# A change to a kernel

A Trainium2 kernel in raw Bass. Each change is traced through the code before it is run; then its result is given, and at the end why.

## The inputs

From the reference program:

~~~python
D_MODEL = 1024
BATCH = 1
SEQ = 512
DEPTH = 1
DEC_BATCH = 8
DEC_SEQ = 1
PAST_LEN = 4096
PAGE_SIZE = 128
PLE_DIM = 256
N_HEADS = 16
QK_NOPE = 64
QK_ROPE = 32
V_HEAD = 64
Q_LORA = 384
KV_LORA = 256
ROPE_THETA = 10000.0
ATTN_SCALE = (QK_NOPE + QK_ROPE) ** -0.5
Q_BLOCK = 128
C_CONV = 512
CONV_WIDTH = 31
CONV_STATE = CONV_WIDTH - 1
N_GROUPS = 4
EXPERTS_PER_GROUP = 8
N_EXPERTS = N_GROUPS * EXPERTS_PER_GROUP
TOP_K = 2
D_EXPERT = 256
MOE_BLOCK = 128
DN_ALPHA = (2 * DEPTH) ** 0.25
DN_BETA = (8 * DEPTH) ** -0.25
LN_EPS = 1e-5
RMS_EPS = 1e-6
NEG_INF = -1e30
OFF_KV = Q_LORA
OFF_KR = OFF_KV + KV_LORA
OFF_CONV = OFF_KR + QK_ROPE
OFF_GA = OFF_CONV + 2 * C_CONV
OFF_GB = OFF_GA + D_MODEL
D_IN = OFF_GB + D_MODEL
IN_OFFSETS = (OFF_KV, OFF_KR, OFF_CONV, OFF_GA, OFF_GB)
kernel_name = "hybrid_conv_mla_hiermoe_deepnorm_step"
~~~

The reference program's inputs, by name, type and shape:

~~~text
x_prompt: float32 [1, 512, 1024]
x_sample: float32 [8, 1, 1024]
cache_ckv: float32 [1, 320, 128, 256]
cache_krope: float32 [1, 320, 128, 32]
state_conv: float32 [1, 8, 30, 512]
page_table: int32 [8, 32]
p_prompt: float32 [1, 1, 512, 256]
p_sample: float32 [1, 8, 1, 256]
w_in: float32 [1, 1024, 3744]
q_norm_g: float32 [1, 384]
w_uq: float32 [1, 384, 1536]
kv_norm_g: float32 [1, 256]
w_uk: float32 [1, 256, 16, 64]
w_uv: float32 [1, 256, 16, 64]
w_o_attn: float32 [1, 1024, 1024]
w_dw: float32 [1, 31, 512]
b_dw: float32 [1, 512]
conv_ln_g: float32 [1, 512]
conv_ln_b: float32 [1, 512]
w_pw2: float32 [1, 512, 1024]
w_out: float32 [1, 1024, 1024]
ln1_g: float32 [1, 1024]
ln1_b: float32 [1, 1024]
w_group: float32 [1, 1024, 4]
w_router: float32 [1, 1024, 32]
w_gate: float32 [1, 32, 1024, 256]
w_up: float32 [1, 32, 1024, 256]
w_down: float32 [1, 32, 256, 1024]
ln2_g: float32 [1, 1024]
ln2_b: float32 [1, 1024]
w_ple_gate: float32 [1, 1024, 1024]
w_ple_proj: float32 [1, 256, 1024]
ple_norm_g: float32 [1, 1024]
~~~

## The kernel

This version passes the check below. Parts that the changes do not touch are left out, as marked.

~~~python
from contextlib import ExitStack
import numpy as np
import concourse.bass as bass
from concourse import mybir
F32 = mybir.dt.float32
I32 = mybir.dt.int32
U32 = mybir.dt.uint32
ALU = mybir.AluOpType
ACT = mybir.ActivationFunctionType
AX = mybir.AxisListType
P = 128
D = 1024
NPR = 512
NS = 8
T = NPR + NS
TH = T // 2
KD = D // P
QL, KVL, ROPE, NOPE, VH = 384, 256, 32, 64, 64
KQ, KKV = QL // P, KVL // P
KR = (KVL + ROPE) // 3
HEADS = 16
PAIRS = HEADS // 2
CC = 512
KC = CC // P
CW = 31
NA = KKV + 1 + KQ + 2 * KC
B_CKV, B_KR, B_CQ, B_CA, B_CB = 0, KKV, KKV + 1, KKV + 1 + KQ, KKV + 1 + KQ + KC
PAIRW = 2 * KQ * P + 2 * KKV * P + 2 * KVL
PAGE, NPAGES = 128, 32
NPOOL = 5 * NS * NPAGES // 4
NEXP, NGRP, EPG, DE = 32, 4, 8, 256
CAP = 64
EPAIRS = NEXP // 2
OVB = 2 * T // CAP
SLOTS = (NEXP + OVB) * CAP
EW = KD * 2 * DE + 2 * D
TILES = 5
ROWS = [P, P, P, P, NS]
N_NRM, LN_STEPS, RND, FD = 10, 10, 13, 8
CONV_STEPS = KC * CW
N_INI = 6
R_EXP, R_EXP2, R_RANK, R_SLOT, R_STEPS = 12, 19, 29, 51, 57
H_X2, H_PLE, H_STEPS, HA_STEPS = 10, 11, 14, 6
SCALE = float((NOPE + ROPE) ** -0.5)
ALPHA = float(2.0 ** 0.25)
LN_EPS, RMS_EPS = 1e-5, 1e-6
BIG = 3.0e38
NEG = -1e30
CI, C1, CU, CM = 0, 128, 256, 384
CTHR = CM + 512
CGID = CTHR + 8
CEID = CGID + 32
CEB = CEID + 32
CM8 = CEB + 32
CTOK = CM8 + 16
CVAL = CTOK + 5
CBLK = CVAL + 5
CSEL = CBLK + 16
NCON = CSEL + 32
VQG, VKG, VBD, VLG, VLB, VDW = 0, 3, 5, 9, 13, 17
NVEC = VDW + KC * CW
A_MIX = 0
A_OT = 4160
A_XT = 8320
A_HT = 12480
A_SIGB = A_HT + B_CA * T
A_EXT = A_HT + NA * T
A_EXS = A_EXT + KC * (CW - 1 + NPR)
A_ACC = A_EXS + KC * NS * CW
A_TMP = A_ACC + KC * T + 80
A_PAIR = A_TMP + 3 * T + 8
A_QT = A_PAIR + 2 * PAIRW
A_KT = A_QT + 4 * T
A_V = A_KT + 4 * NPR
A_P = A_V + 2 * NPR
A_PT = A_P + 2 * 1280
A_KRING = A_PT + 2 * 2048
A_RQ = A_KRING + 2 * 3072
A_SML = A_RQ + T
A_END1 = A_SML + 2053
A_RC = A_PT + 80
A_RS = A_RC + T
A_ERING = A_PAIR
A_SG = A_ERING + 2 * 20 * P
A_S = A_SG + T
A_WUV = A_S + 4104
A_PC = A_WUV + 2048
A_PTS = A_PC + 512
A_OLAT = A_PTS + 512
A_OLT = A_OLAT + 256
A_WO = A_OLT + 512
A_WBIG = A_EXT
A_RT = A_WBIG + 8192
A_X1 = A_RT + 2048
A_LN = A_X1 + TILES * D
A_RW = A_LN + 2048
A_X1T = A_RW + 288
A_W0 = A_X1T + 1024
A_W1 = A_OT
A_XG = A_MIX
A_XGT = A_XG + 2048
A_HS = A_XGT + 1024
A_HTS = A_HS + 512
assert A_HTS + 256 <= A_OT
A_Y = A_W1 + 2 * EW
A_PLT = A_Y + 2048
assert A_PLT + 2 * T <= A_EXT
A_ROWS = A_LN
A_WPP = A_W1
A_PG = A_X1T
A_F = A_W0
ARENA = max(A_END1, A_W0 + 2 * EW)
def decoder_layer(nc, a, o):
    ctx = ExitStack()
    with ctx:
        def sb(name, shape, dt=F32):
            return ctx.enter_context(nc.sbuf_tensor(name, shape, dt))
        def sem(name):
            return ctx.enter_context(nc.semaphore(name))
        arena = sb("arena", [P, ARENA])
        ps = ctx.enter_context(nc.psum_tensor("ps", [P, 8, 512], F32))
        def at(off, n):
            return arena[:, off:off + n]
# ... lines 124 to 126 left out
        eps = sb("eps", [P, 2])
        ident, ones, utri, maskw = con[:, CI:CI + P], con[:, C1:C1 + P], con[:, CU:CU + P], con[:, CM:CM + 512]
# ... lines 129 to 141 left out
        def take(n):
            small[0] += n
            return at(small[0] - n, n)
# ... lines 145 to 157 left out
        POFF = [0, 128, 384, 768]
# ... lines 159 to 162 left out
        def sqc(c):
            return at(A_S + c * T, T)
# ... lines 165 to 171 left out
        S = at(A_S, 4104)
# ... lines 173 to 188 left out
        wpp = at(A_WPP, 2 * D).rearrange("p (k n) -> p k n", k=2)
        x1 = at(A_X1, TILES * D).rearrange("p (t n) -> p t n", t=TILES)
        lnr = at(A_LN, 2 * D).rearrange("p (t n) -> p t n", t=2)
        rw = at(A_RW, KD * 36).rearrange("p (k n) -> p k n", k=KD)
        x1T = at(A_X1T, KD * P).rearrange("p (k n) -> p k n", k=KD)
        plT = at(A_PLT, 2 * T).rearrange("p (k t) -> p k t", k=2)
        bst = sb("bst", [P, 2, 6])
        mv = sb("mv", [P, 2])
        rstd = sb("rstd", [P, 2])
        rt = [A_RT]
        def route(n, dt=F32):
            rt[0] += n
            v = at(rt[0] - n, n)
            return v if dt == F32 else v.bitcast(dt)
        def by_tile(n, dt=F32):
            return route(TILES * n, dt).rearrange("p (t n) -> p t n", t=TILES)
        L = by_tile(40)
        gv, gi, ev, ei = by_tile(8), by_tile(8, U32), by_tile(8), by_tile(8, U32)
        gf = route(TILES)
# ... lines 208 to 214 left out
        gates = sb("gates", [P, 2, TILES])
# ... lines 216 to 222 left out
        wx = [at(A_W0, 2 * EW).rearrange("p (x n) -> p x n", x=2), at(A_W1, 2 * EW).rearrange("p (x n) -> p x n", x=2)]
        xg = at(A_XG, 2 * D).rearrange("p (s n) -> p s n", s=2)
        xgT = at(A_XGT, KD * P).rearrange("p (k n) -> p k n", k=KD)
        sgE = at(A_HS, 256)
        hs = at(A_HS + 256, 256)
        htT = at(A_HTS, 256).rearrange("p (c n) -> p c n", c=2)
        yb = at(A_Y, 2 * D).rearrange("p (s n) -> p s n", s=2)
        ln2r = at(A_ROWS, 2 * D).rearrange("p (t n) -> p t n", t=2)
        pgr = at(A_PG, D)
        fb = at(A_F, 10 * D).rearrange("p (s n) -> p s n", s=10)
        fbT = at(A_F + 9 * D, D).rearrange("p (k n) -> p k n", k=KD)
        zeros = at(A_MIX, D)
        x1d = nc.dram_tensor("x1_scratch", (T, D), F32, kind="Internal").ap()
        ybd = nc.dram_tensor("y_scratch", (SLOTS, D), F32, kind="Internal").ap()
        tokd = nc.dram_tensor("token_of_slot", (SLOTS, 1), F32, kind="Internal").ap()
        s_con = sem("s_con")
        s_x = sem("s_x")
        s_w1 = [sem("s_w1a"), sem("s_w1b")]
        s_ini = sem("s_ini")
# ... lines 242 to 307 left out
        s_yz = sem("s_yz")
        s_tk = sem("s_tk")
        s_tl = sem("s_tl")
        s_out = sem("s_out")
        s_wx = [[sem("s_w00"), sem("s_w01")], [sem("s_w10"), sem("s_w11")]]
        s_plw = sem("s_plw")
        s_plg = sem("s_plg")
        s_gt = [[sem("s_gt00"), sem("s_gt01")], [sem("s_gt10"), sem("s_gt11")]]
        s_h = sem("s_h")
        s_hd = sem("s_hd")
        s_hsc = sem("s_hsc")
        s_yo = [sem("s_yoa"), sem("s_yob")]
        s_own = sem("s_own")
        class Moe:
            def __init__(self, n):
                self.ic = sem(n + "ic")
                self.xg = [sem(n + "xga"), sem(n + "xgb")]
                self.xt = sem(n + "xt")
                self.xa = sem(n + "xa")
                self.xd = sem(n + "xd")
# ... lines 328 to 338 left out
        def kpage(s, j):
            return kring[0:KR, s, j * 3 * P:(j + 1) * 3 * P]
        def vpage(s, j):
            return kring[:, s, j * KVL:(j + 1) * KVL]
        def overflow(eng, blocks, body):
            with eng.Fori(0, OVB // 4) as i:
                for s in range(2):
                    with eng.If(blocks > 4 * i + 2 * s):
                        body(EPAIRS + 2 * i + s, s, EPAIRS // 2 + i)
        block = ctx.enter_context(nc.Block())
        @block.sync
        def _(sp):
# ... lines 351 to 384 left out
            def k_pages(r, g, s):
                sp.load(numbers, pages[0:1, bass.ds(8 * (16 * r + g), 4)])
                for j in range(4):
                    pg = sp.snap(numbers[j], min_val=0, max_val=NPOOL - 1)
                    sp.dma_start(kpage(s, j), a["kT"][bass.ds(pg, 1)].rearrange("a p n -> (a p) n")).then_inc(s_k[s], 16)
            def v_pages(r, g, s):
                sp.load(numbers, pages[0:1, bass.ds(8 * (16 * r + g), 4)])
                for j in range(4):
                    pg = sp.snap(numbers[j], min_val=0, max_val=NPOOL - 1)
                    sp.dma_start(vpage(s, j), a["vc"][bass.ds(pg, 1)].rearrange("a p n -> (a p) n")).then_inc(s_k[s], 16)
# ... lines 395 to 430 left out
            sp.wait_ge(s_mt, KD)
            sp.dma_start(x1[:, 0:4], a["x"][0:NPR].rearrange("(t p) n -> p t n", p=P)).then_inc(s_wb, 16)
            sp.dma_start(x1[0:NS, 4], a["x"][NPR:T]).then_inc(s_wb, 16)
            sp.dma_start(lnr[:], a["lnrows"][:, 0:2]).then_inc(s_wb, 16)
            for x in range(2):
# ... lines 436 to 438 left out
            for t in range(TILES):
                sp.wait_ge(s_fd, FD * (t + 1))
                sp.dma_start(x1d[t * P:t * P + ROWS[t]], x1[0:ROWS[t], t]).then_inc(s_x1, 16)
            sp.wait_ge(s_f, TILES)
            sp.dma_start(wbig[:], a["w_plg"]).then_inc(s_plg, 16)
            sp.dma_start(plT[:], a["plT"]).then_inc(s_plw, 16)
            sp.dma_start(ln2r[:], a["lnrows"][:, 2:4]).then_inc(s_plw, 16)
            sp.wait_ge(s_r, R_STEPS)
            sp.dma_start(pgr[:], a["lnrows"][:, 4]).then_inc(s_plw, 16)
            with sp.Fori(1, EPAIRS // 2) as i:
                for s in range(2):
# ... lines 450 to 455 left out
            def weights(p, s, n):
                sp.wait_ge(moe.y, p - 1)
                sp.sem_inc(s_own, 1)
                for x in range(2):
                    e = sp.value_load(ovi[0:1, bass.ds(2 * (p - EPAIRS) + x, 1)], min_val=0, max_val=NEXP - 1)
                    sp.dma_start(wx[s][:, x], a["wexp"][bass.ds(e, 1)].rearrange("a p n -> (a p) n")
                                 ).then_inc(s_wx[s][x], 16)
            overflow(sp, blocks, weights)
            sp.wait_ge(s_ovr, 1)
            sp.dma_start(wpp[:], a["w_plp"]).then_inc(s_plw, 16)
            for t in range(TILES):
                sp.wait_ge(s_hd, H_STEPS * (t + 1))
                sp.dma_start(o["y"][t * P:t * P + ROWS[t]], fb[0:ROWS[t], 6 + t % 2]).then_inc(s_yo[t % 2], 16)
            sp.wait_ge(s_yo[0], 48)
            sp.wait_ge(s_yo[1], 32)
            sp.wait_ge(s_out, 64)
        @block.tensor
        def _(pe):
            mm = nc.tensor.matmul
            tr = nc.tensor.transpose
            pe.wait_ge(s_x, 32)
            def a_block(b, s, n):
                pe.wait_ge(s_w1[s], 16 * n)
                if not (isinstance(b, int) and b < 2):
                    pe.wait_ge(s_ht, b - 1)
                for k in range(KD):
                    for h in range(2):
                        x = mm(ps[:, 2 * s + h, 0:TH], w1[:, s, k], xT[:, k, h * TH:(h + 1) * TH],
                               start=(k == 0), stop=(k == KD - 1))
                x.then_inc(s_ha, 1)
# ... lines 486 to 502 left out
            WQ, WK, WV, WL = 0, 2 * KQ * P, 2 * KQ * P + KKV * P, 2 * KQ * P + 2 * KKV * P
# ... lines 504 to 519 left out
            def gen_kv(p, s):
                pe.wait_ge(s_ga, 4 * p + 1)
                pe.wait_ge(s_gd, 6 * p + 2)
                for c in range(KKV):
                    mm(ps[:, 0, :], pw[:, s, WK + c * P:WK + (c + 1) * P], hT[:, B_CKV + c, 0:NPR],
                       start=(c == 0), stop=(c == KKV - 1))
                for j in range(4):
                    for c in range(KKV):
                        y = mm(ps[:, 1, j * P:(j + 1) * P], hT[:, B_CKV + c, j * P:(j + 1) * P],
                               pw[:, s, WV + c * P:WV + (c + 1) * P], start=(c == 0), stop=(c == KKV - 1))
                y.then_inc(s_g, 1)
            def gen_lat(p, s):
                pe.wait_ge(s_ga, 4 * p + 4)
                pe.wait_ge(s_gd, 6 * p + 5)
                for x in range(2):
                    for c in range(KKV):
                        y = mm(ps[:, 0, (2 * x + c) * NS:(2 * x + c + 1) * NS],
                               pw[0:64, s, WL + x * KVL + c * P:WL + x * KVL + (c + 1) * P],
                               qT[0:64, s, x, NPR:T], start=True, stop=True)
                y.then_inc(s_g, 1)
# ... lines 540 to 572 left out
            def values(p, s):
                pe.wait_ge(s_ta, 4 * (p + 1))
                pe.wait_ge(s_td, 4 * (p + 1))
                for j in range(4):
                    for x in range(2):
                        y = mm(ps[64 * x:64 * x + 64, 7, j * P:NPR], vv[:, s, j, 64 * x:64 * x + 64],
                               pT[:, x, j, j * P:NPR], start=(j == 0), stop=(j == 3))
                y.then_inc(s_o, 1)
# ... lines 581 to 658 left out
            def k_new(r):
                pe.wait_ge(s_ske, 1 + 17 * r + 15)
                for bb in range(4):
                    for c in range(3):
                        y = mm(ps[32 * bb:32 * bb + 32, 4, 0:1], qcur[:, c, bb], knew[:, c, bb:bb + 1],
                               start=(c == 0), stop=(c == 2))
                y.then_inc(s_sk, 1)
            def v_new(r):
                pe.wait_ge(s_rnd, RND * r + 11)
                pe.wait_ge(s_pte, 1 + 18 * r)
                tr(ps[0:NS, 6, 0:P], pnm[:, :], ident).then_inc(s_pt, 1)
                pe.wait_ge(s_pte, 1 + 18 * r + 1)
                pe.wait_ge(s_on, 1 + r)
                pe.sem_inc(s_own, 1)
                for bb in range(4):
                    y = mm(ps[32 * bb:32 * bb + 32, 7, 0:KVL], pnT[:, 32 * bb:32 * bb + 32], ckvs[:, :],
                           start=True, stop=False)
                y.then_inc(s_ov, 1)
            def v_turn(r, g):
                s = g % 2
                pe.wait_ge(s_pcx, 17 * r + g + 2)
                if g == 0:
                    pe.wait_ge(s_ske, 1 + 17 * r + 17)
                elif g >= 2:
                    pe.wait_ge(s_pte, 1 + 18 * r + g)
                for u in range(2):
                    y = tr(ps[:, 4 + s, u * P:(u + 1) * P], pc[:, s, u * P:(u + 1) * P], ident)
                y.then_inc(s_pt, 1)
# ... lines 687 to 699 left out
            def o_turn(r):
                pe.wait_ge(s_on, 1 + r + 1)
                for c in range(KKV):
                    y = tr(ps[:, 6, c * P:(c + 1) * P], olat[:, c * P:(c + 1) * P], ident)
                y.then_inc(s_pt, 1)
# ... lines 705 to 736 left out
            def b_block(j, s, n):
                pe.wait_ge(s_wo[s], 16 * n)
                if isinstance(j, int) and j < 2:
                    pe.wait_ge(s_da, 1 + 16)
                    pe.wait_ge(s_dd, 1 + 8)
                else:
                    pe.wait_ge(s_bt, j - 1)
                for k in range(KD):
                    for h in range(2):
                        y = mm(ps[:, 2 * s + h, 0:TH], wo[:, s, k], oT[:, k, h * TH:(h + 1) * TH],
                               start=(k == 0), stop=(k == KD - 1))
                y.then_inc(s_b, 1)
# ... lines 749 to 784 left out
            mm(ps[:, 7, 0:TILES * 32], ones, pf[:, 0:TILES].rearrange("p t e -> p (t e)"), start=False, stop=True)
            mm(ps[:, 7, 256:288], ones, pf[:, TILES], start=True, stop=True).then_inc(s_rp, 1)
            pe.wait_ge(s_tl, 16)
            tr(ps[:, 6, 0:SLOTS // P], tokrow[:, :], ident[0:SLOTS // P, 0:SLOTS // P]).then_inc(s_rp, 1)
            def experts(m, p, xslot, n):
                w = wx[xslot]
                pe.wait_ge(m.xg[xslot], 16 * n)
                if not (isinstance(p, int) and p == 0):
                    pe.wait_ge(m.xa, p)
                    pe.wait_ge(m.xd, p)
                for k in range(KD):
                    y = tr(ps[:, k // 4, (k % 4) * P:(k % 4 + 1) * P], xg[:, xslot, k * P:(k + 1) * P], ident)
                y.then_inc(m.xt, 1)
                pe.wait_ge(m.xa, p + 1)
                pe.wait_ge(m.xd, p + 1)
                pe.wait_ge(s_wx[xslot][0], 16 * n)
                pe.wait_ge(s_wx[xslot][1], 16 * n)
                for k in range(KD):
                    for x in range(2):
                        y = mm(ps[64 * x:64 * x + 64, 2, :], xgT[:, k, 64 * x:64 * x + 64],
                               w[:, x, k * 512:(k + 1) * 512], start=(k == 0), stop=(k == KD - 1))
                y.then_inc(m.h, 1)
                pe.wait_ge(m.hs, p + 1)
                for c in range(2):
                    y = tr(ps[:, 4, c * P:(c + 1) * P], hs[:, c * P:(c + 1) * P], ident)
                y.then_inc(m.ht, 1)
                pe.wait_ge(m.he, p + 1)
                if not (isinstance(p, int) and p == 0):
                    pe.wait_ge(m.ya, p)
                    pe.wait_ge(m.yd, p)
                for c in range(2):
                    for h in range(2):
                        for x in range(2):
                            o0 = KD * 512 + c * D + h * 512
                            y = mm(ps[64 * x:64 * x + 64, 6 + h, :], htT[:, c, 64 * x:64 * x + 64],
                                   w[:, x, o0:o0 + 512], start=(c == 0), stop=(c == 1))
                y.then_inc(m.y, 1)
            pe.wait_ge(s_r, R_STEPS)
            for s in range(2):
                experts(moe, s, s, 1)
            with pe.Fori(1, EPAIRS // 2) as i:
                for s in range(2):
                    experts(moe, 2 * i + s, s, i + 1)
            blocks = pe.value_load(ovi[0:1, 16:17], min_val=0, max_val=OVB)
            overflow(pe, blocks, lambda p, s, n: experts(moe, p, s, n + 1))
            pe.wait_ge(s_ovr, 1)
            for t in range(TILES):
                n = ROWS[t]
                if t == 0:
                    pe.wait_ge(s_plw, 64)
                    pe.wait_ge(s_plg, 16)
                else:
                    pe.wait_ge(s_hd, H_STEPS * (t - 1) + H_PLE)
                for k in range(2):
                    for h in range(2):
                        mm(ps[0:n, 2 + h, :], plT[:, k, t * P:t * P + n], wpp[:, k, h * 512:(h + 1) * 512],
                           start=(k == 0), stop=(k == 1))
                pe.wait_ge(s_hd, H_STEPS * t + H_X2)
                for k in range(KD):
                    y = tr(ps[:, 4 + k // 4, (k % 4) * P:(k % 4) * P + n], fb[0:n, 4, k * P:(k + 1) * P], ident[0:n, 0:n])
                y.then_inc(s_h, 1)
                pe.wait_ge(s_hsc, HA_STEPS * t + 3)
                for k in range(KD):
                    for h in range(2):
                        y = mm(ps[0:n, h, :], fbT[:, k, 0:n], wbig[:, k, h * 512:(h + 1) * 512],
                               start=(k == 0), stop=(k == KD - 1))
                y.then_inc(s_h, 1)
        @block.scalar
        def _(act):
            av = nc.scalar.activation
            for b in range(2):
                act.wait_ge(s_ha, b + 1)
                av(hTh[:, b], ps[:, 2 * b:2 * b + 2, 0:TH], ACT.Copy).then_inc(s_ht, 1)
            with act.Fori(1, NA // 2) as i:
                for s in range(2):
                    act.wait_ge(s_ha, 2 * i + s + 1)
                    av(hTh[:, bass.ds(2 * i + s, 1)].rearrange("p a h t -> p (a h) t"), ps[:, 2 * s:2 * s + 2, 0:TH],
                       ACT.Copy).then_inc(s_ht, 1)
            act.wait_ge(s_ht, NA)
            av(tmp[64:128, 0], hT[0:64, B_KR], ACT.Copy).then_inc(s_kro, 1)
            act.wait_ge(s_ini, N_INI)
            act.wait_ge(s_ss, 1)
            av(tmph[:, 1], ps[:, 4:6, 0:TH], ACT.Sqrt, bias=eps[:, 0:1], scale=1.0 / KVL).then_inc(s_rt, 1)
            act.wait_ge(s_ss, 2)
            av(tmph[:, 2], ps[:, 6:8, 0:TH], ACT.Sqrt, bias=eps[:, 0:1], scale=1.0 / QL).then_inc(s_rt, 1)
            for c in range(KC):
                av(hT[:, B_CB + c], hT[:, B_CB + c], ACT.Sigmoid).then_inc(s_u, 1)
            def out_q(p, s, x):
                act.wait_ge(s_g, 4 * p + 1 + 2 * x)
                av(qTh[0:64, s, x], ps[0:64, 0:2, 0:TH], ACT.Copy).then_inc(s_ga, 1)
            def out_k(p, s):
                act.wait_ge(s_g, 4 * p + 2)
                for x in range(2):
                    av(kT[0:64, s, x], ps[64 * x:64 * x + 64, 0, :], ACT.Copy).then_inc(s_ga, 1)
            def soft(p, x):
                hh = 2 * p + x
                for n, i in enumerate((0, 2, 1, 3)):
                    act.wait_ge(s_mx, 4 * hh + n + 1)
                    nc.scalar.mul(nb[:, x, i:i + 1], mx[:, x, i:i + 1], -SCALE).then_inc(s_nb, 1)
                    act.wait_ge(s_nb, 4 * hh + n + 1)
                    q = prob[:, x, POFF[i]:POFF[i] + (i + 1) * P]
                    av(q, q, ACT.Exp, bias=nb[:, x, i:i + 1], scale=SCALE, accum_out=rs[:, x, i:i + 1]).then_inc(s_ex, 1)
            def out_p(p, x):
                hh = 2 * p + x
                if not (isinstance(p, int) and p == 0):
                    act.wait_ge(s_o, p)
                for n, (bank, i) in enumerate(((7, 1), (6, 3))):
                    act.wait_ge(s_tp, 3 * hh + n + 2)
                    av(pT[:, x, 0:i + 1, i * P:(i + 1) * P], ps[:, bank, 0:(i + 1) * P].rearrange("p (j q) -> p j q", q=P),
                       ACT.Copy).then_inc(s_ta, 1)
            def out_o(p):
                act.wait_ge(s_o, p + 1)
                dst = oT[:, p, 0:NPR] if isinstance(p, int) else \
                    oT[:, bass.ds(p, 1), 0:NPR].rearrange("p a t -> p (a t)")
                av(dst, ps[:, 7, :], ACT.Copy).then_inc(s_ot, 1)
            def pair(p, s, first=False, last=False):
                q = 1 - s
# ... lines 902 to 926 left out
            for c in range(KC):
                act.wait_ge(s_ln, 2 + c)
                av(sqc(c), aT[:, c], ACT.Square).then_inc(s_sqc, 1)
            act.wait_ge(s_cm, 2)
            av(tmph[:, 1], ps[:, 4:6, 0:TH], ACT.Sqrt, bias=eps[:, 1:2], scale=1.0 / CC).then_inc(s_sqc, 1)
# ... lines 932 to 940 left out
            def gate(r, jj, u):
                act.wait_ge(s_d, 4 + 12 * r + 3 * jj + u + 1)
                if u == 0:
                    act.wait_ge(s_dd, 1 + 4 * r + jj)
                    av(sgh, ps[:, 0:2, 0:TH], ACT.Sigmoid).then_inc(s_da, 1)
                else:
                    av(sigBh[:, bass.ds(4 * r + jj, 1)].rearrange("p a h t -> p (a h) t"), ps[:, 0:2, 0:TH],
                       ACT.Sigmoid).then_inc(s_da, 1)
            def next_block(s, j):
                act.dma_start(er[:, s], a["wgate"][j].rearrange("a p k m -> (a p) k m")
                              ).then_inc(s_er[s], 16)
            with act.Fori(0, 2) as r:
                for half in range(2):
                    for q in range(6):
# ... lines 955 to 966 left out
                        for g in range(lo, hi):
                            if half == 0:
                                act.wait_ge(s_sk, 17 * r + g + 1)
                                av(S[:, g * 256:(g + 1) * 256], ps[:, 4 + g % 2, 0:256], ACT.Copy).then_inc(s_ske, 1)
                            else:
                                if g == 0:
                                    act.wait_ge(s_rnd, RND * r + 10)
                                    av(rsum[:, 16:17], S[:, 4096:4097], ACT.Exp, bias=sm[:, 1:2],
                                       scale=SCALE).then_inc(s_pcx, 1)
                                if g >= 2:
                                    act.wait_ge(s_pt, 18 * r + g)
                                av(pc[:, g % 2], S[:, g * 256:(g + 1) * 256], ACT.Exp, bias=sm[:, 1:2], scale=SCALE,
                                   accum_out=rsum[:, g:g + 1]).then_inc(s_pcx, 1)
                    if half == 0:
                        act.wait_ge(s_sk, 17 * r + 17)
                        av(S[:, 4096:4097], ps[:, 4, 0:1], ACT.Copy).then_inc(s_ske, 1)
            act.wait_ge(s_os, 1)
            av(oT[:, :, NPR:T], ps[:, 4, 0:PAIRS * NS].rearrange("p (k b) -> p k b", k=PAIRS), ACT.Copy).then_inc(s_ose, 1)
            def x1_out(t):
                n = ROWS[t]
                act.wait_ge(s_fx, t + 1)
                if t >= 1:
                    act.wait_ge(s_fl, t)
                for h in range(2):
                    av(x1T[:, 4 * h:4 * h + 4, 0:n], ps[:, 4 + h, :].rearrange("p (k n) -> p k n", k=4)[:, :, 0:n],
                       ACT.Copy).then_inc(s_fe, 1)
            for t in range(TILES):
                act.wait_ge(s_fd, FD * t + 4)
                av(rstd[0:ROWS[t], 0:1], mv[0:ROWS[t], 1:2], ACT.Sqrt, bias=eps[0:ROWS[t], 1:2]).then_inc(s_fa, 1)
                if t >= 1:
                    x1_out(t - 1)
# ... lines 998 to 1002 left out
            def experts(m, p, xs, n):
                act.wait_ge(m.xt, p + 1)
                av(xgT[:, 0:4], ps[:, 0, :].rearrange("p (k n) -> p k n", k=4), ACT.Copy).then_inc(m.xa, 1)
                act.wait_ge(m.h, p + 1)
                av(sgE, ps[:, 2, 0:DE], ACT.Silu).then_inc(m.sg, 1)
                act.wait_ge(m.y, p + 1)
                if not (isinstance(n, int) and n == 0):
                    act.wait_ge(m.yw[xs], 16 * n)
                av(yb[:, xs, 0:512], ps[:, 6, :], ACT.Copy).then_inc(m.ya, 1)
                act.wait_ge(m.ya, p + 1)
                act.wait_ge(m.yd, p + 1)
                rows = ybd[p * P:(p + 1) * P] if isinstance(p, int) else ybd[bass.ds(p * P, P)]
                act.dma_start(rows, yb[:, xs]).then_inc(m.yw[xs], 16)
# ... lines 1016 to 1022 left out
            blocks = act.value_load(ovi[0:1, 16:17], min_val=0, max_val=OVB)
            def extra(p, s, n):
                experts(moe, p, s, n)
                act.wait_ge(moe.yw[s], 16 * n + 16)
                act.sem_inc(s_own, 1)
            overflow(act, blocks, extra)
            act.wait_ge(moe.yw[0], 16 * EPAIRS // 2)
            act.wait_ge(moe.yw[1], 16 * EPAIRS // 2)
            act.sem_inc(s_ovr, 1)
            for t in range(TILES):
                n = ROWS[t]
                act.wait_ge(s_hd, H_STEPS * t + 6)
                av(rstd[0:n, 0:1], mv[0:n, 1:2], ACT.Sqrt, bias=eps[0:n, 1:2]).then_inc(s_hsc, 1)
                act.wait_ge(s_h, 2 * t + 1)
                for h in range(2):
                    av(fbT[:, 4 * h:4 * h + 4, 0:n], ps[:, 4 + h, :].rearrange("p (k n) -> p k n", k=4)[:, :, 0:n],
                       ACT.Copy).then_inc(s_hsc, 1)
                act.wait_ge(s_h, 2 * t + 2)
                av(fb[0:n, 5], ps[0:n, 0:2, :].rearrange("p h n -> p (h n)"), ACT.Sigmoid).then_inc(s_hsc, 1)
                act.wait_ge(s_hd, H_STEPS * t + H_PLE)
                av(fb[0:n, 8], fb[0:n, 5], ACT.Square, accum_out=rstd[0:n, 0:1]).then_inc(s_hsc, 1)
                act.wait_ge(s_hsc, HA_STEPS * t + 5)
                av(rstd[0:n, 1:2], rstd[0:n, 0:1], ACT.Sqrt, bias=eps[0:n, 0:1], scale=1.0 / D).then_inc(s_hsc, 1)
        @block.vector
        def _(dve):
            v = nc.vector
            v.memset(zeros, 0.0).then_inc(s_ini, 1)
            v.memset(eps[:, 0:1], RMS_EPS).then_inc(s_ini, 1)
            v.memset(eps[:, 1:2], LN_EPS).then_inc(s_ini, 1)
            v.memset(ext[:, :, 0:CW - 1], 0.0).then_inc(s_ini, 1)
            v.memset(qlat, 0.0).then_inc(s_ini, 1)
            v.memset(qrs, 0.0).then_inc(s_ini, 1)
# ... lines 1055 to 1065 left out
            dve.wait_ge(s_nrm, 2)
            v.tensor_tensor(kr, kr, tmp[64:128, 0], ALU.add).then_inc(s_nrm, 1)
            dve.wait_ge(s_rt, 1)
            v.reciprocal(tmp[:, 1], tmp[:, 1]).then_inc(s_nrm, 1)
            dve.wait_ge(s_nrm, 4)
            for c in range(KKV):
# ... lines 1072 to 1074 left out
            dve.wait_ge(s_rt, 2)
            v.reciprocal(tmp[:, 2], tmp[:, 2]).then_inc(s_nrm, 1)
            dve.wait_ge(s_nrm, 7)
            for c in range(KQ):
# ... lines 1079 to 1081 left out
            def glu():
                for c in range(KC):
                    dve.wait_ge(s_u, c + 1)
                    v.tensor_tensor(ext[:, c, CW - 1:CW - 1 + NPR], hT[:, B_CA + c, 0:NPR], hT[:, B_CB + c, 0:NPR],
                                    ALU.mult).then_inc(s_gl, 1)
                    v.tensor_tensor(exs[:, c, :, CW - 1], hT[:, B_CA + c, NPR:T], hT[:, B_CB + c, NPR:T],
                                    ALU.mult).then_inc(s_gl, 1)
            def conv_s():
                e3 = exw.rearrange("p (b w) -> p b w", b=NS)
                for c in range(KC):
                    w = vec[:, VDW + c * CW:VDW + (c + 1) * CW].unsqueeze(1).to_broadcast([P, NS, CW])
                    dve.wait_ge(s_gl, 2 * c + 2)
                    v.tensor_tensor(e3, exs[:, c], w, ALU.mult).then_inc(s_sc, 1)
                    dve.wait_ge(s_sc, 3 * c + 1)
                    v.tensor_reduce(aT[:, c, NPR:T], e3, AX.X, ALU.add).then_inc(s_sc, 1)
                    dve.wait_ge(s_sc, 3 * c + 2)
                    v.tensor_scalar(aT[:, c, NPR:T], aT[:, c, NPR:T], vec[:, VBD + c:VBD + c + 1], None,
                                    ALU.add).then_inc(s_sc, 1)
            def out_q(p, s, x):
                dve.wait_ge(s_g, 4 * p + 1 + 2 * x)
                v.tensor_tensor(qTh[64:128, s, x], ps[64:128, 0:2, 0:TH],
                                rq[64:128].rearrange("p (h t) -> p h t", h=2), ALU.mult).then_inc(s_gd, 1)
                dve.wait_ge(s_gd, 6 * p + 1 + 3 * x)
                dst = qrr[64:128, :, 2 * p + x] if isinstance(p, int) else \
                    qrr[64:128, :, bass.ds(2 * p + x, 1)].rearrange("p b a -> p (b a)")
                v.tensor_copy(dst, qT[64:128, s, x, NPR:T]).then_inc(s_gd, 1)
            def out_v(p, s):
                dve.wait_ge(s_g, 4 * p + 2)
                v.tensor_copy(vf[:, s], ps[:, 1, :]).then_inc(s_gd, 1)
            def out_lat(p):
                dve.wait_ge(s_g, 4 * p + 4)
                for x in range(2):
                    sl = slice(2 * p + x, 2 * p + x + 1) if isinstance(p, int) else bass.ds(2 * p + x, 1)
                    y = v.tensor_copy(qlat[:, :, :, sl].rearrange("p c b a -> p c (b a)"),
                                      ps[:, 0, 16 * x:16 * x + 16].rearrange("p (c b) -> p c b", b=NS))
                y.then_inc(s_gd, 1)
            def masks(p, x):
                hh = 2 * p + x
                if not (isinstance(p, int) and p == 0):
                    dve.wait_ge(s_tp, 3 * (hh - 1))
                for n, i in enumerate((0, 2, 1, 3)):
                    dve.wait_ge(s_s, 3 * hh + (1, 1, 2, 3)[n])
                    dve.sem_inc(s_own, 1)
                    bank, c0 = (2, 3, 2, 4)[i], P if i == 2 else 0
                    w = (i + 1) * P
                    v.tensor_tensor_reduce(prob[:, x, POFF[i]:POFF[i] + w], ps[:, bank, c0:c0 + w], maskw[:, 512 - w:512],
                                           1.0, -BIG, ALU.add, ALU.max, mx[:, x, i:i + 1]).then_inc(s_mx, 1)
            def scale(p, x):
                hh = 2 * p + x
                for n, i in enumerate((0, 2, 1, 3)):
                    dve.wait_ge(s_ex, 4 * hh + n + 1)
                    v.reciprocal(rr[:, x, i:i + 1], rs[:, x, i:i + 1]).then_inc(s_rc, 1)
                    dve.wait_ge(s_rc, 4 * hh + n + 1)
                    q = prob[:, x, POFF[i]:POFF[i] + (i + 1) * P]
                    v.tensor_scalar(q, q, rr[:, x, i:i + 1], None, ALU.mult).then_inc(s_pr, 1)
            def out_p(p, x):
                hh = 2 * p + x
                if not (isinstance(p, int) and p == 0):
                    dve.wait_ge(s_o, p)
                dve.wait_ge(s_tp, 3 * hh + 1)
                for i in (0, 2):
                    c0 = P if i == 2 else 0
                    v.tensor_copy(pT[:, x, 0:i + 1, i * P:(i + 1) * P],
                                  ps[:, 5, c0:c0 + (i + 1) * P].rearrange("p (j q) -> p j q", q=P)).then_inc(s_td, 1)
# ... lines 1146 to 1214 left out
            def gated(r, jj):
                dve.wait_ge(s_d, 4 + 12 * r + 3 * jj + 2)
                dve.wait_ge(s_da, 1 + 8 * r + 2 * jj + 1)
                v.tensor_tensor(mixh[:, bass.ds(4 * r + jj, 1)].rearrange("p a h t -> p (a h) t"),
                                ps[:, 2:4, 0:TH], sgh, ALU.mult).then_inc(s_dd, 1)
# ... lines 1220 to 1255 left out
            def b_block(j, s):
                dve.wait_ge(s_b, j + 1)
                sl = slice(j, j + 1) if isinstance(j, int) else bass.ds(j, 1)
                if not (isinstance(j, int) and j == 0):
                    dve.wait_ge(s_mt, j)
                v.tensor_tensor(sgh, ps[:, 2 * s:2 * s + 2, 0:TH],
                                sigBh[:, sl].rearrange("p a h t -> p (a h) t"), ALU.mult).then_inc(s_bt, 1)
                dve.wait_ge(s_bt, j + 1)
                m = mixT[:, sl].rearrange("p a t -> p (a t)")
                v.tensor_tensor(m, m, sg, ALU.add).then_inc(s_mt, 1)
# ... lines 1266 to 1270 left out
            def norm(n, x, stats_sem, base, root_sem, root_n, g, b):
                for hh in range(2):
                    v.bn_stats(bst[0:n, hh], x[:, hh * 512:(hh + 1) * 512]).then_inc(stats_sem, 1)
                dve.wait_ge(stats_sem, base + 2)
                v.bn_aggr(mv[0:n], bst[0:n].rearrange("p h s -> p (h s)")).then_inc(stats_sem, 1)
                dve.wait_ge(root_sem, root_n)
                v.reciprocal(rstd[0:n, 1:2], rstd[0:n, 0:1]).then_inc(stats_sem, 1)
                dve.wait_ge(stats_sem, base + 4)
                v.tensor_scalar(x, x, mv[0:n, 0:1], rstd[0:n, 1:2], ALU.subtract, ALU.mult).then_inc(stats_sem, 1)
                dve.wait_ge(stats_sem, base + 5)
                v.tensor_tensor(x, x, g[0:n], ALU.mult).then_inc(stats_sem, 1)
                dve.wait_ge(stats_sem, base + 6)
                v.tensor_tensor(x, x, b[0:n], ALU.add).then_inc(stats_sem, 1)
            def logits(t):
                n = ROWS[t]
                dve.wait_ge(s_fl, t + 1)
                v.tensor_copy(L[0:n, t, 0:4], ps[0:n, 6, 0:4]).then_inc(s_r, 1)
                v.tensor_copy(L[0:n, t, 8:40], ps[0:n, 6, 4:36]).then_inc(s_r, 1)
# ... lines 1289 to 1308 left out
            def step(ins):
                ins.then_inc(s_r, 1)
                count[0] += 1
                dve.wait_ge(s_r, count[0])
            dve.wait_ge(s_r, count[0])
            def b3(x, n):
                return x.unsqueeze(2).to_broadcast([P, TILES, n])
            def cb(off, n):
                return con[:, off:off + n].unsqueeze(1).to_broadcast([P, TILES, n])
# ... lines 1318 to 1380 left out
            def experts(m, p, xs, n):
                dve.wait_ge(m.xt, p + 1)
                v.tensor_copy(xgT[:, 4:8], ps[:, 1, :].rearrange("p (k n) -> p k n", k=4)).then_inc(m.xd, 1)
                dve.wait_ge(m.sg, p + 1)
                v.tensor_tensor(hs, ps[:, 2, DE:2 * DE], sgE, ALU.mult).then_inc(m.hs, 1)
                dve.wait_ge(m.ht, p + 1)
                v.tensor_copy(htT, ps[:, 4, 0:256].rearrange("p (c n) -> p c n", c=2)).then_inc(m.he, 1)
                dve.wait_ge(m.y, p + 1)
                if not (isinstance(n, int) and n == 0):
                    dve.wait_ge(m.yw[xs], 16 * n)
                v.tensor_copy(yb[:, xs, 512:1024], ps[:, 7, :]).then_inc(m.yd, 1)
            for s in range(2):
                experts(moe, s, s, 0)
            with dve.Fori(1, EPAIRS // 2) as i:
                for s in range(2):
                    experts(moe, 2 * i + s, s, i)
            blocks = dve.value_load(ovi[0:1, 16:17], min_val=0, max_val=OVB)
            overflow(dve, blocks, lambda p, s, n: experts(moe, p, s, n))
            dve.wait_ge(s_plw, 64)
            for t in range(TILES):
                n, b = ROWS[t], H_STEPS * t
                dve.wait_ge(s_gt[t % 2][0], 16 * (t // 2 + 1))
                v.tensor_scalar(fb[0:n, t % 2], fb[0:n, t % 2], gates[0:n, 0, t:t + 1], None, ALU.mult).then_inc(s_hd, 1)
                dve.wait_ge(s_hd, b + 1)
                dve.wait_ge(s_gt[t % 2][1], 16 * (t // 2 + 1))
                v.scalar_tensor_tensor(out=fb[0:n, 8], in0=fb[0:n, 2 + t % 2], scalar=gates[0:n, 1, t:t + 1],
                                       in1=fb[0:n, t % 2], op0=ALU.mult, op1=ALU.add).then_inc(s_hd, 1)
                dve.wait_ge(s_hd, b + 2)
                x = fb[0:n, 4]
                v.scalar_tensor_tensor(out=x, in0=x1[0:n, t], scalar=ALPHA, in1=fb[0:n, 8], op0=ALU.mult,
                                       op1=ALU.add).then_inc(s_hd, 1)
                dve.wait_ge(s_hd, b + 3)
                norm(n, x, s_hd, b + 3, s_hsc, HA_STEPS * t + 1, ln2r[:, 0], ln2r[:, 1])
                dve.wait_ge(s_hsc, HA_STEPS * t + 4)
                v.tensor_tensor(fb[0:n, 5], fb[0:n, 5], ps[0:n, 2:4, :].rearrange("p h n -> p (h n)"),
                                ALU.mult).then_inc(s_hd, 1)
                dve.wait_ge(s_hsc, HA_STEPS * t + 6)
                v.reciprocal(rstd[0:n, 1:2], rstd[0:n, 1:2]).then_inc(s_hd, 1)
                dve.wait_ge(s_hd, b + 12)
                if t >= 2:
                    dve.wait_ge(s_yo[t % 2], 16 * (t // 2))
                y = fb[0:n, 6 + t % 2]
                v.scalar_tensor_tensor(out=y, in0=fb[0:n, 5], scalar=rstd[0:n, 1:2], in1=pgr[0:n], op0=ALU.mult,
                                       op1=ALU.mult).then_inc(s_hd, 1)
                dve.wait_ge(s_hd, b + 13)
                v.tensor_tensor(y, y, x, ALU.add).then_inc(s_hd, 1)
        @block.gpsimd
        def _(pool):
            gp = nc.gpsimd
            pool.wait_ge(s_nrm, 3)
            for s in range(2):
                for x in range(2):
                    gp.tensor_copy(kT[64:128, s, x], hT[64:128, B_KR, 0:NPR]).then_inc(s_kf, 1)
            numbers = [pool.alloc_register(f"pool_page{j}") for j in range(4)]
            def k_pages(r, g, s):
                pool.load(numbers, pages[0:1, bass.ds(8 * (16 * r + g) + 4, 4)])
                for j in range(4):
                    pg = pool.snap(numbers[j], min_val=0, max_val=NPOOL - 1)
                    pool.dma_start(kpage(s, 4 + j), a["kT"][bass.ds(pg, 1)].rearrange("a p n -> (a p) n")
                                   ).then_inc(s_kp[s], 16)
            def v_pages(r, g, s):
                pool.load(numbers, pages[0:1, bass.ds(8 * (16 * r + g) + 4, 4)])
                for j in range(4):
                    pg = pool.snap(numbers[j], min_val=0, max_val=NPOOL - 1)
                    pool.dma_start(vpage(s, 4 + j), a["vc"][bass.ds(pg, 1)].rearrange("a p n -> (a p) n")
                                   ).then_inc(s_kp[s], 16)
# ... lines 1447 to 1469 left out
            for t in range(TILES):
                n = ROWS[t]
                for k in range(2):
                    gp.indirect_dma_start(tokd, bass.IndirectOffsetOnAxis(ap=slotu[0:n, k, t:t + 1], axis=0),
                                         con[0:n, CTOK + t:CTOK + t + 1], None).then_inc(s_tk, 16)
            pool.wait_ge(s_tk, 32 * TILES)
            pool.wait_ge(s_r, R_SLOT + 2)
# ... lines 1477 to 1479 left out
            def gather(m, p, xs):
                sl = slice(p, p + 1) if isinstance(p, int) else bass.ds(p, 1)
                if not (isinstance(p, int) and p < 2):
                    pool.wait_ge(m.xt, p - 1)
                gp.tensor_copy(idc[:, xs:xs + 1], idx[:, sl]).then_inc(m.ic, 1)
                pool.wait_ge(m.ic, p + 1)
                pool.sem_inc(s_own, 1)
                gp.indirect_dma_start(xg[:, xs], None, x1d, bass.IndirectOffsetOnAxis(ap=idc[:, xs:xs + 1], axis=0)
                                      ).then_inc(m.xg[xs], 16)
            for s in range(2):
                gather(moe, s, s)
            with pool.Fori(1, EPAIRS // 2) as i:
                for s in range(2):
                    gather(moe, 2 * i + s, s)
            blocks = pool.value_load(ovi[0:1, 16:17], min_val=0, max_val=OVB)
            overflow(pool, blocks, lambda p, s, n: gather(moe, p, s))
            pool.wait_ge(s_ovr, 1)
            for t in range(TILES):
                n = ROWS[t]
                if t >= 2:
                    pool.wait_ge(s_hd, H_STEPS * (t - 2) + 2)
                for k in range(2):
                    gp.indirect_dma_start(fb[0:n, 2 * k + t % 2], None, ybd,
                                         bass.IndirectOffsetOnAxis(ap=slotu[0:n, k, t:t + 1], axis=0)
                                         ).then_inc(s_gt[t % 2][k], 16)
def constants():
    con = np.zeros((P, NCON), np.float32)
    q = np.arange(P)
    con[:, CI:CI + P] = np.eye(P)
    con[:, C1:C1 + P] = 1.0
# ... lines 1510 to 1534 left out
def chunks(w, p=P):
    return w.reshape(-1, p, w.shape[-1]).transpose(1, 0, 2)
# ... lines 1537 to 1544 left out
    def blocks(w):
        return chunks(w).reshape(P, -1, w.shape[1] // P, P).transpose(2, 0, 1, 3)
# ... lines 1547 to 1551 left out
    def by_pair(w):
        return w.reshape(KKV, P, PAIRS, 2 * w.shape[-1]).transpose(2, 1, 0, 3).reshape(PAIRS, P, -1)
# ... lines 1554 to 1556 left out
    gates = np.concatenate([blocks(w_in[:, o_ga:o_ga + D]), blocks(i["w_pw2"][0]), blocks(w_in[:, o_ga + D:])], 2)
# ... lines 1558 to 1581 left out
OUTS = {"y": (T, D), "ckv": (P, KKV, T), "krope": (ROPE, T), "conv_p": (P, KC, CW - 1), "conv_s": (P, KC, NS, CW)}
def kernel(**inputs):
# ... lines 1584 to 1587 left out
    a = {n: nc.dram_tensor(f"in_{n}", v.shape, mybir.dt.from_np(v.dtype), kind="ExternalInput").ap()
         for n, v in arrays.items()}
    o = {n: nc.dram_tensor(f"out_{n}", s, F32, kind="ExternalOutput").ap() for n, s in OUTS.items()}
# ... lines 1591 to 1601 left out
~~~

## The check

Each version is built for the chip and then run in the instruction-level simulator with its race detector on. The run must end, and the outputs must be finite and agree with the reference within bounds. A version can fail by a data race, a semaphore race, a deadlock, NaN or inf, wrong values, a read of memory that it has not written, or a refusal by the build. The simulator fills memory that was never written with NaN and refuses most reads of bytes that still belong to an earlier tile.

## Change 1, to the kernel above

~~~diff
--- before.py
+++ after.py
@@ -40,7 +40,7 @@
 CONV_STEPS = KC * CW
 N_INI = 6
 R_EXP, R_EXP2, R_RANK, R_SLOT, R_STEPS = 12, 19, 29, 51, 57
-H_X2, H_PLE, H_STEPS, HA_STEPS = 10, 11, 14, 6
+HF_STEPS, HB_STEPS = 9, 4
 SCALE = float((NOPE + ROPE) ** -0.5)
 ALPHA = float(2.0 ** 0.25)
 LN_EPS, RMS_EPS = 1e-5, 1e-6
@@ -104,7 +104,7 @@
 assert A_HTS + 256 <= A_OT
 A_Y = A_W1 + 2 * EW
 A_PLT = A_Y + 2048
-assert A_PLT + 2 * T <= A_EXT
+assert A_PLT + 2 * T <= A_EXT and 12 * D <= 2 * EW
 A_ROWS = A_LN
 A_WPP = A_W1
 A_PG = A_X1T
@@ -195,6 +195,7 @@
         bst = sb("bst", [P, 2, 6])
         mv = sb("mv", [P, 2])
         rstd = sb("rstd", [P, 2])
+        rms = sb("rms", [P, 2])
         rt = [A_RT]
         def route(n, dt=F32):
             rt[0] += n
@@ -229,7 +230,8 @@
         yb = at(A_Y, 2 * D).rearrange("p (s n) -> p s n", s=2)
         ln2r = at(A_ROWS, 2 * D).rearrange("p (t n) -> p t n", t=2)
         pgr = at(A_PG, D)
-        fb = at(A_F, 10 * D).rearrange("p (s n) -> p s n", s=10)
+        fb = at(A_F, 12 * D).rearrange("p (s n) -> p s n", s=12)
+        FX = (4, 10)
         fbT = at(A_F + 9 * D, D).rearrange("p (k n) -> p k n", k=KD)
         zeros = at(A_MIX, D)
         x1d = nc.dram_tensor("x1_scratch", (T, D), F32, kind="Internal").ap()
@@ -314,8 +316,12 @@
         s_plg = sem("s_plg")
         s_gt = [[sem("s_gt00"), sem("s_gt01")], [sem("s_gt10"), sem("s_gt11")]]
         s_h = sem("s_h")
-        s_hd = sem("s_hd")
-        s_hsc = sem("s_hsc")
+        s_hf = sem("s_hf")
+        s_hr = sem("s_hr")
+        s_hc = sem("s_hc")
+        s_hg = sem("s_hg")
+        s_hs = sem("s_hs")
+        s_hb = sem("s_hb")
         s_yo = [sem("s_yoa"), sem("s_yob")]
         s_own = sem("s_own")
         class Moe:
@@ -464,7 +470,7 @@
             sp.wait_ge(s_ovr, 1)
             sp.dma_start(wpp[:], a["w_plp"]).then_inc(s_plw, 16)
             for t in range(TILES):
-                sp.wait_ge(s_hd, H_STEPS * (t + 1))
+                sp.wait_ge(s_hb, HB_STEPS * (t + 1))
                 sp.dma_start(o["y"][t * P:t * P + ROWS[t]], fb[0:ROWS[t], 6 + t % 2]).then_inc(s_yo[t % 2], 16)
             sp.wait_ge(s_yo[0], 48)
             sp.wait_ge(s_yo[1], 32)
@@ -828,22 +834,26 @@
             blocks = pe.value_load(ovi[0:1, 16:17], min_val=0, max_val=OVB)
             overflow(pe, blocks, lambda p, s, n: experts(moe, p, s, n + 1))
             pe.wait_ge(s_ovr, 1)
+            pe.wait_ge(s_plw, 64)
+            pe.wait_ge(s_plg, 16)
             for t in range(TILES):
-                n = ROWS[t]
-                if t == 0:
-                    pe.wait_ge(s_plw, 64)
-                    pe.wait_ge(s_plg, 16)
-                else:
-                    pe.wait_ge(s_hd, H_STEPS * (t - 1) + H_PLE)
+                n, b = ROWS[t], 2 + 4 * (t % 2)
+                if t >= 2:
+                    pe.wait_ge(s_hb, HB_STEPS * (t - 2) + 1)
                 for k in range(2):
                     for h in range(2):
-                        mm(ps[0:n, 2 + h, :], plT[:, k, t * P:t * P + n], wpp[:, k, h * 512:(h + 1) * 512],
+                        mm(ps[0:n, b + h, :], plT[:, k, t * P:t * P + n], wpp[:, k, h * 512:(h + 1) * 512],
                            start=(k == 0), stop=(k == 1))
-                pe.wait_ge(s_hd, H_STEPS * t + H_X2)
+                pe.wait_ge(s_hf, HF_STEPS * (t + 1))
+                if t >= 1:
+                    pe.wait_ge(s_hc, 2 * t)
                 for k in range(KD):
-                    y = tr(ps[:, 4 + k // 4, (k % 4) * P:(k % 4) * P + n], fb[0:n, 4, k * P:(k + 1) * P], ident[0:n, 0:n])
+                    y = tr(ps[:, 4 + k // 4, (k % 4) * P:(k % 4) * P + n], fb[0:n, FX[t % 2], k * P:(k + 1) * P],
+                           ident[0:n, 0:n])
                 y.then_inc(s_h, 1)
-                pe.wait_ge(s_hsc, HA_STEPS * t + 3)
+                pe.wait_ge(s_hc, 2 * (t + 1))
+                if t >= 1:
+                    pe.wait_ge(s_hg, t)
                 for k in range(KD):
                     for h in range(2):
                         y = mm(ps[0:n, h, :], fbT[:, k, 0:n], wbig[:, k, h * 512:(h + 1) * 512],
@@ -1029,20 +1039,32 @@
             act.wait_ge(moe.yw[0], 16 * EPAIRS // 2)
             act.wait_ge(moe.yw[1], 16 * EPAIRS // 2)
             act.sem_inc(s_ovr, 1)
-            for t in range(TILES):
+            def front(t):
                 n = ROWS[t]
-                act.wait_ge(s_hd, H_STEPS * t + 6)
-                av(rstd[0:n, 0:1], mv[0:n, 1:2], ACT.Sqrt, bias=eps[0:n, 1:2]).then_inc(s_hsc, 1)
+                act.wait_ge(s_hf, HF_STEPS * t + 6)
+                av(rstd[0:n, 0:1], mv[0:n, 1:2], ACT.Sqrt, bias=eps[0:n, 1:2]).then_inc(s_hr, 1)
+            def turned(t):
+                n = ROWS[t]
                 act.wait_ge(s_h, 2 * t + 1)
                 for h in range(2):
                     av(fbT[:, 4 * h:4 * h + 4, 0:n], ps[:, 4 + h, :].rearrange("p (k n) -> p k n", k=4)[:, :, 0:n],
-                       ACT.Copy).then_inc(s_hsc, 1)
+                       ACT.Copy).then_inc(s_hc, 1)
+            front(0)
+            turned(0)
+            for t in range(TILES):
+                n = ROWS[t]
+                if t + 1 < TILES:
+                    front(t + 1)
                 act.wait_ge(s_h, 2 * t + 2)
-                av(fb[0:n, 5], ps[0:n, 0:2, :].rearrange("p h n -> p (h n)"), ACT.Sigmoid).then_inc(s_hsc, 1)
-                act.wait_ge(s_hd, H_STEPS * t + H_PLE)
-                av(fb[0:n, 8], fb[0:n, 5], ACT.Square, accum_out=rstd[0:n, 0:1]).then_inc(s_hsc, 1)
-                act.wait_ge(s_hsc, HA_STEPS * t + 5)
-                av(rstd[0:n, 1:2], rstd[0:n, 0:1], ACT.Sqrt, bias=eps[0:n, 0:1], scale=1.0 / D).then_inc(s_hsc, 1)
+                if t >= 1:
+                    act.wait_ge(s_hs, 2 * t)
+                av(fb[0:n, 5], ps[0:n, 0:2, :].rearrange("p h n -> p (h n)"), ACT.Sigmoid).then_inc(s_hg, 1)
+                if t + 1 < TILES:
+                    turned(t + 1)
+                act.wait_ge(s_hb, HB_STEPS * t + 1)
+                av(fb[0:n, 8], fb[0:n, 5], ACT.Square, accum_out=rms[0:n, 0:1]).then_inc(s_hs, 1)
+                act.wait_ge(s_hs, 2 * t + 1)
+                av(rms[0:n, 1:2], rms[0:n, 0:1], ACT.Sqrt, bias=eps[0:n, 0:1], scale=1.0 / D).then_inc(s_hs, 1)
         @block.vector
         def _(dve):
             v = nc.vector
@@ -1397,33 +1419,39 @@
             blocks = dve.value_load(ovi[0:1, 16:17], min_val=0, max_val=OVB)
             overflow(dve, blocks, lambda p, s, n: experts(moe, p, s, n))
             dve.wait_ge(s_plw, 64)
+            def front(t):
+                n, b = ROWS[t], HF_STEPS * t
+                dve.wait_ge(s_gt[t % 2][0], 16 * (t // 2 + 1))
+                v.tensor_scalar(fb[0:n, t % 2], fb[0:n, t % 2], gates[0:n, 0, t:t + 1], None, ALU.mult).then_inc(s_hf, 1)
+                dve.wait_ge(s_hf, b + 1)
+                dve.wait_ge(s_gt[t % 2][1], 16 * (t // 2 + 1))
+                v.scalar_tensor_tensor(out=fb[0:n, 11], in0=fb[0:n, 2 + t % 2], scalar=gates[0:n, 1, t:t + 1],
+                                       in1=fb[0:n, t % 2], op0=ALU.mult, op1=ALU.add).then_inc(s_hf, 1)
+                dve.wait_ge(s_hf, b + 2)
+                x = fb[0:n, FX[t % 2]]
+                v.scalar_tensor_tensor(out=x, in0=x1[0:n, t], scalar=ALPHA, in1=fb[0:n, 11], op0=ALU.mult,
+                                       op1=ALU.add).then_inc(s_hf, 1)
+                dve.wait_ge(s_hf, b + 3)
+                norm(n, x, s_hf, b + 3, s_hr, t + 1, ln2r[:, 0], ln2r[:, 1])
+            front(0)
             for t in range(TILES):
-                n, b = ROWS[t], H_STEPS * t
-                dve.wait_ge(s_gt[t % 2][0], 16 * (t // 2 + 1))
-                v.tensor_scalar(fb[0:n, t % 2], fb[0:n, t % 2], gates[0:n, 0, t:t + 1], None, ALU.mult).then_inc(s_hd, 1)
-                dve.wait_ge(s_hd, b + 1)
-                dve.wait_ge(s_gt[t % 2][1], 16 * (t // 2 + 1))
-                v.scalar_tensor_tensor(out=fb[0:n, 8], in0=fb[0:n, 2 + t % 2], scalar=gates[0:n, 1, t:t + 1],
-                                       in1=fb[0:n, t % 2], op0=ALU.mult, op1=ALU.add).then_inc(s_hd, 1)
-                dve.wait_ge(s_hd, b + 2)
-                x = fb[0:n, 4]
-                v.scalar_tensor_tensor(out=x, in0=x1[0:n, t], scalar=ALPHA, in1=fb[0:n, 8], op0=ALU.mult,
-                                       op1=ALU.add).then_inc(s_hd, 1)
-                dve.wait_ge(s_hd, b + 3)
-                norm(n, x, s_hd, b + 3, s_hsc, HA_STEPS * t + 1, ln2r[:, 0], ln2r[:, 1])
-                dve.wait_ge(s_hsc, HA_STEPS * t + 4)
-                v.tensor_tensor(fb[0:n, 5], fb[0:n, 5], ps[0:n, 2:4, :].rearrange("p h n -> p (h n)"),
-                                ALU.mult).then_inc(s_hd, 1)
-                dve.wait_ge(s_hsc, HA_STEPS * t + 6)
-                v.reciprocal(rstd[0:n, 1:2], rstd[0:n, 1:2]).then_inc(s_hd, 1)
-                dve.wait_ge(s_hd, b + 12)
+                if t + 1 < TILES:
+                    front(t + 1)
+                n, b = ROWS[t], HB_STEPS * t
+                dve.wait_ge(s_hg, t + 1)
+                p0 = 2 + 4 * (t % 2)
+                v.tensor_tensor(fb[0:n, 5], fb[0:n, 5], ps[0:n, p0:p0 + 2, :].rearrange("p h n -> p (h n)"),
+                                ALU.mult).then_inc(s_hb, 1)
+                dve.wait_ge(s_hs, 2 * t + 2)
+                v.reciprocal(rms[0:n, 1:2], rms[0:n, 1:2]).then_inc(s_hb, 1)
+                dve.wait_ge(s_hb, b + 2)
                 if t >= 2:
                     dve.wait_ge(s_yo[t % 2], 16 * (t // 2))
                 y = fb[0:n, 6 + t % 2]
-                v.scalar_tensor_tensor(out=y, in0=fb[0:n, 5], scalar=rstd[0:n, 1:2], in1=pgr[0:n], op0=ALU.mult,
-                                       op1=ALU.mult).then_inc(s_hd, 1)
-                dve.wait_ge(s_hd, b + 13)
-                v.tensor_tensor(y, y, x, ALU.add).then_inc(s_hd, 1)
+                v.scalar_tensor_tensor(out=y, in0=fb[0:n, 5], scalar=rms[0:n, 1:2], in1=pgr[0:n], op0=ALU.mult,
+                                       op1=ALU.mult).then_inc(s_hb, 1)
+                dve.wait_ge(s_hb, b + 3)
+                v.tensor_tensor(y, y, fb[0:n, FX[t % 2]], ALU.add).then_inc(s_hb, 1)
         @block.gpsimd
         def _(pool):
             gp = nc.gpsimd
@@ -1497,7 +1525,7 @@
             for t in range(TILES):
                 n = ROWS[t]
                 if t >= 2:
-                    pool.wait_ge(s_hd, H_STEPS * (t - 2) + 2)
+                    pool.wait_ge(s_hf, HF_STEPS * (t - 2) + 2)
                 for k in range(2):
                     gp.indirect_dma_start(fb[0:n, 2 * k + t % 2], None, ybd,
                                          bass.IndirectOffsetOnAxis(ap=slotu[0:n, k, t:t + 1], axis=0)
~~~

### Trace

1. Hunks in order.
- Constants: `H_X2, H_PLE, H_STEPS, HA_STEPS` become `HF_STEPS, HB_STEPS = 9, 4`.
- The assert gains `12 * D <= 2 * EW`.
- A new `rms` tile, [P, 2].
- `fb` grows from 10 to 12 slots, and `FX = (4, 10)`.
- Semaphores `s_hd`, `s_hsc` become `s_hf, s_hr, s_hc, s_hg, s_hs, s_hb`.
- SP output wait moves to `s_hb`.
- PE: projection banks alternate 2,3 and 6,7; the transposes (banks 4,5) and the gate matmul (banks 0,1) get new waits.
- ACT: split into `front`, `turned` and a loop body, interleaved one tile ahead.
- DVE: split into `front(t)` and a back part, with `front(t + 1)` issued before back t; the temporary moves from slot 8 to slot 11.
- Pool: gather wait moves to `s_hf`.

2. Space. EW = 8·512 + 2·1024 = 6144, so 2·EW = 12288 = 12·D, and the assert holds with equality. `A_F = A_W0` and ARENA reaches at least `A_W0 + 2 * EW`, so slots 10 and 11 lie inside the arena. `rms` adds 8 bytes per partition. This closes.

3. Are slots 10 and 11 free of expert weights? They lie under `wx[0]`. The DVE's first `fb` access waits on `s_gt`, fed by Pool gathers that follow `pool.wait_ge(s_ovr, 1)`. ACT raises `s_ovr` after waiting `moe.y` inside each `experts` and after both `moe.yw` totals. The PE reads of `wx[0]` are therefore over. Slot 11 is written by the `scalar_tensor_tensor` before it is read, and slot 10 by `front(1)`. Closed by the `s_ovr` chain.

4. Banks 6 and 7. They last held expert outputs, read by ACT (`m.ya`) and DVE (`m.yd`). ACT waits both before its store and then raises `s_ovr`, and PE waits that before its projection. For t = 2 the pair 2,3 is reused under `s_hb >= 1`, the multiply of t = 0 that read it; for t = 3 the pair 6,7 is reused under `s_hb >= 5`, the multiply of t = 1. No bank conflict there.

5. Count of `s_hf` per `front`. The body increments once for the `tensor_scalar`, once for the first `scalar_tensor_tensor` and once for the second: 3. Then `norm(n, x, s_hf, b + 3, ...)` increments for two `bn_stats` (4, 5), `bn_aggr` (6), `reciprocal` (7), `tensor_scalar` (8), multiply by g (9) and add of b (10). The total is 10, but `HF_STEPS` is 9. Does the old count agree with 10? `H_X2` was 10, and 10 + 4 back steps gave `H_STEPS` 14. The earlier user of `norm` has `FD=8`, which is one step plus norm's seven. So norm has seven increments and the new constant is one short.

6. First trip, t = 0. DVE waits are relative to b = 0 and are right: `base + 6` = 9 releases the add `v.tensor_tensor(x, x, b[0:n], ALU.add)`, which writes `fb[0:n, 4]` and brings `s_hf` to 10. ACT's wait of 6 is `bn_aggr`, also right. PE runs `pe.wait_ge(s_hf, HF_STEPS * (t + 1))`, that is 9, with no `s_hc` wait at t = 0. It then transposes `fb[0:n, FX[0], ...]`, slot 4. Value 9 is the completion of the multiply. The same value releases the DVE add and the PE transposes. Does anything else hold PE back? Its other waits are `s_plw`, `s_plg` and `s_ovr`, none of which follows the add. A PE read of slot 4 and the DVE write of slot 4 are unordered. This is a data race on tile 0.

7. Second trip, t = 1, b = 9. After `front(0)` the semaphore heads for 10. The first `tensor_scalar` of `front(1)` takes it to 11, but the next wait is `s_hf >= 10`, already met by the add of `front(0)`. The `scalar_tensor_tensor` then reads `fb[0:n, 1]` with no wait for the in-place multiply just issued. The Trainium skill says that the Vector engine's drain does not make a same-engine read after write safe. ACT's `front(1)` waits 15, while `bn_aggr` of tile 1 is increment 16; 15 is the second `bn_stats`. So ACT can read `mv` before or during its rewrite. Every later trip drifts by one more: at t = 4, b = 36 while the true start is 40.

8. Pool with the drift. At t = 2 it waits 2, which is right. At t = 3 it waits 11, but the read of slots 1 and 3 by tile 1's second step is increment 12, so the gather may overwrite a slot still being read.

9. Back part count. `s_hb` has multiply, reciprocal, `scalar_tensor_tensor` and add: 4, equal to `HB_STEPS`. Waits `b + 2`, `b + 3` and SP's 4(t + 1) match. `s_hs` has 2 per tile, `s_hc` 2, `s_hg` 1, `s_hr` 1, and their waits match.

10. Is slot 5 still safe now that the tiles overlap? For t = 1 ACT's Sigmoid waits `s_h >= 4` and `s_hs >= 2`, then writes `fb[0:n, 5]`. `s_hs` = 2 is the Sqrt of tile 0. DVE then does the reciprocal and the `scalar_tensor_tensor` that reads slot 5 for tile 0, reaching `s_hb` = 3. `s_h` = 4 needs only `front(1)`, which DVE issues before back 0. No `s_hb >= 3` wait stands before the Sigmoid. A second data race is possible here, independent of the count.

11. `rms` itself: ACT's Square of t waits `s_hb >= 4t + 1`. On DVE that multiply is issued after the wait for tile t − 1's `scalar_tensor_tensor` (`b + 3`), which read `rms`. Ordered.

12. Deadlock? Too small a constant makes waits earlier, never unreachable. PE at t waits `s_hc` 2t and `s_hg` t, both raised by ACT for tile t − 1 from earlier PE work. DVE back 0 waits `s_hg` 1 after `front(1)`, whose Sqrt ACT issues before Sigmoid 0. No cycle appears.

13. Weighing. The wait for 9 of 10 increments leaves PE's transposes unordered with the final norm add already at tile 0, on every schedule. The drifted DVE and ACT waits and the slot 5 overlap follow. Each semaphore here has one incrementing engine, so a semaphore race is less likely to be named, and wrong values would come only after the detector. The forecast is a data race, first on `fb` slot 4.

Verdict before the run: it fails with a data race (chance of passing: 2 in 100).

### Result

The version failed with a data race.

~~~text
RaceCondition: Single-core race (core 0)
READ(arena) without proper synchronization with prior op WRITE(arena) which is DVE instruction #811, but this READ is only synchronized with DVE instructions through #810.
Prior Instruction I-6212 : DVE TensorTensor wait:S[s_hf]>=9 out=[dt.float32@arena_set+42576:[[50768, 128], [1, 1024]]] in=[dt.float32@arena_set+42576:[[50768, 128], [1, 1024]], dt.float32@arena_set+36144:[[50768, 128], [1, 1024]]] op=AluOpType.add  update:S[s_hf]++1
Current Instruction I-2975 :  PE Matmult wait:S[s_hf]>=9 out=[dt.float32@ps_set+2048:[[4096, 128], [1, 128]]] in=[dt.float32@con_set:[[1074, 128], [1, 128]], dt.float32@arena_set+42576:[[50768, 128], [1, 128]]] start_tensor_calc=True stop_tensor_calc=True is_transpose=True tile_size=(128, 128) tile_position=(0, 0) 
~~~

## Trying a fix

Steps 5 and 6 found it: the message's PE Matmult waits `s_hf` >= 9, DVE #810, while the add #811, itself waiting 9, writes `fb` slot 4 at 42576. `HF_STEPS` must be 10. Step 10's slot 5 overlap needs its own wait; at t = 4 no `front(t + 1)` covers it.

~~~diff
--- before.py
+++ after.py
@@ -41,5 +41,5 @@
 N_INI = 6
 R_EXP, R_EXP2, R_RANK, R_SLOT, R_STEPS = 12, 19, 29, 51, 57
-HF_STEPS, HB_STEPS = 9, 4
+HF_STEPS, HB_STEPS = 10, 4
 SCALE = float((NOPE + ROPE) ** -0.5)
 ALPHA = float(2.0 ** 0.25)
@@ -1059,4 +1059,5 @@
                 if t >= 1:
                     act.wait_ge(s_hs, 2 * t)
+                    act.wait_ge(s_hb, HB_STEPS * (t - 1) + 3)
                 av(fb[0:n, 5], ps[0:n, 0:2, :].rearrange("p h n -> p (h n)"), ACT.Sigmoid).then_inc(s_hg, 1)
                 if t + 1 < TILES:
~~~

With 10, PE waits for the final add and every later wait in DVE, ACT and Pool lands on its own increment. The Sigmoid's new wait names the previous tile's `scalar_tensor_tensor`, the last reader of slot 5. That instruction needs only ACT work issued earlier and output stores two tiles back, so no cycle arises. Banks, `FX` slots, `rms` and `fbT` recount as ordered. A hidden fault in reused arena bytes is the remaining risk. Chance of passing: 90 in 100.

The patched version passed the check.

The run confirms the pair of edits on the simulator; the patched version was not run on a chip, and neither hunk was tested alone. The first hunk removes the reported race. The second removes a race at t = 4 that follows from the printed waits and that no run showed. No overlap of the change that was safe is given up; the kept `s_hs` wait before the Sigmoid is now redundant. The forecast's "needs only ACT work issued earlier and output stores" is false: DVE issues `front(t)` first, and that needs Pool's gathers through `s_gt`.

## Why change 1 failed

The rule comes from the code's count and the message: where every step raises one counter, as in `front`, a wait on it for the last writer must reach that writer's own increment. In the earlier kernel, `H_X2` = 10 supplied it for the transposes. The new value also realigns each `HF_STEPS * t` base in DVE, ACT and Pool.

Slot 5 has the mirror rule: an overwrite must be ordered after the last reader. Before the change ACT's Sqrt waited `H_STEPS * t + 6`, behind all of the previous tile.

A chip would be exposed too. The Trainium skill's architecture overview says engines run independently and order only through semaphores, so PE can transpose values from before the bias add.

The trace in hindsight. The forecast was right. Steps 5 and 6 decided it.

Step 10 has false words: "`s_h` = 4 needs only `front(1)`". PE's gate matmul at t = 1 also waits `s_hc` 4 and `s_hg` 1. Its finding does not hold at t = 1 either. Before Sigmoid 1, ACT runs `front(2)`, whose `s_hf` wait reaches increments that DVE issues after the whole back part of tile 0. The same covers t = 2 and 3. At t = 4 there is no `front(t + 1)`: `s_hs` 8 and `s_h` 10 both can come before tile 3's `scalar_tensor_tensor` reads slot 5. The failing run did not reach that race. The patched version lacks it, because Sigmoid there also waits `HB_STEPS * (t - 1) + 3`.

The drifts of steps 7 and 8 recount correctly; the failing run stopped before showing them. The deciding count rests on printed lines; steps 3 and 4 also lean on ACT's `experts` calls for the ordinary pairs, and step 5 on the earlier call of `norm`, which are left out.

To carry over. When one step counter is split into several, recount every increment, including those inside a called helper such as `norm`, against the new per-trip constant. When trips are overlapped, check that each buffer's overwrite is ordered after its last reader, directly or through other waits, and not only after an earlier step, and check the last trip apart, where the look-ahead call that orders the others is missing.
